# A change to a kernel

A Trainium2 kernel in raw Bass. Each change is traced through the code before it is run; then its result is given, and at the end why.

## The inputs

From the reference program:

~~~python
D_MODEL = 2048
BATCH = 1
SEQ = 256
DEPTH = 2
DIFF_HEADS = 6
DIFF_HD = 64
DIFF_VD = 2 * DIFF_HD
GLA_HEADS = 4
GLA_DK = 64
GLA_DV = 128
GLA_GATE_RANK = 16
GLA_TAU = 16.0
GLA_CHUNK = 64
MLA_HEADS = 6
MLA_Q_RANK = 512
MLA_KV_RANK = 256
MLA_NOPE = 128
MLA_ROPE = 64
MLA_VD = 128
ROPE_THETA = 10000.0
D_FF = 5632
Q_BLOCK = 128
EPS = 1e-6
IN_SPLIT_SIZES = (
    DIFF_HEADS * 2 * DIFF_HD,
    DIFF_HEADS * 2 * DIFF_HD,
    DIFF_HEADS * DIFF_VD,
    GLA_HEADS * GLA_DK,
    GLA_HEADS * GLA_DK,
    GLA_HEADS * GLA_DV,
    GLA_GATE_RANK,
    GLA_HEADS * GLA_DV,
    MLA_Q_RANK,
    MLA_KV_RANK,
    MLA_ROPE,
)
IN_COLS = sum(IN_SPLIT_SIZES)
MIX_WIDTH = DIFF_HEADS * DIFF_VD + GLA_HEADS * GLA_DV + MLA_HEADS * MLA_VD
kernel_name = "hybrid_diffattn_gla_mla_parallel_heads"
_drawn_inputs = setup_inputs
def setup_inputs(seed: int = 0) -> dict:
    key = jax.random.key(seed)
    ks = jax.random.split(key, 24)
    f32 = jnp.float32
    def w(k, shape, fan_in):
        return jax.random.normal(k, shape, f32) * (fan_in ** -0.5)
    def gain(k, shape):
        return 1.0 + 0.02 * jax.random.normal(k, shape, f32)
    return {
        "x": jax.random.normal(ks[0], (BATCH, SEQ, D_MODEL), f32),
        "positions": jnp.broadcast_to(jnp.arange(SEQ, dtype=jnp.int32), (BATCH, SEQ)),
        "attn_norm": gain(ks[1], (DEPTH, D_MODEL)),
        "w_in": w(ks[2], (DEPTH, D_MODEL, IN_COLS), D_MODEL),
        "diff_lambda_q1": 0.1 * jax.random.normal(ks[3], (DEPTH, DIFF_HD), f32),
        "diff_lambda_k1": 0.1 * jax.random.normal(ks[4], (DEPTH, DIFF_HD), f32),
        "diff_lambda_q2": 0.1 * jax.random.normal(ks[5], (DEPTH, DIFF_HD), f32),
        "diff_lambda_k2": 0.1 * jax.random.normal(ks[6], (DEPTH, DIFF_HD), f32),
        "diff_subln": gain(ks[7], (DEPTH, DIFF_VD)),
        "gla_gate_w": w(ks[8], (DEPTH, GLA_GATE_RANK, GLA_HEADS * GLA_DK), GLA_GATE_RANK),
        "gla_gate_b": 0.01 * jax.random.normal(ks[9], (DEPTH, GLA_HEADS * GLA_DK), f32),
        "gla_norm": gain(ks[10], (DEPTH, GLA_DV)),
        "mla_q_norm": gain(ks[11], (DEPTH, MLA_Q_RANK)),
        "mla_w_q_b": w(ks[12], (DEPTH, MLA_Q_RANK, MLA_HEADS * (MLA_NOPE + MLA_ROPE)), MLA_Q_RANK),
        "mla_kv_norm": gain(ks[13], (DEPTH, MLA_KV_RANK)),
        "mla_w_kv_b": w(ks[14], (DEPTH, MLA_KV_RANK, MLA_HEADS * (MLA_NOPE + MLA_VD)), MLA_KV_RANK),
        "w_out": w(ks[15], (DEPTH, MIX_WIDTH, D_MODEL), MIX_WIDTH),
        "ffn_norm": gain(ks[16], (DEPTH, D_MODEL)),
        "w_gate": w(ks[17], (DEPTH, D_MODEL, D_FF), D_MODEL),
        "w_up": w(ks[18], (DEPTH, D_MODEL, D_FF), D_MODEL),
        "w_down": w(ks[19], (DEPTH, D_FF, D_MODEL), D_FF),
        "final_norm": gain(ks[20], (D_MODEL,)),
    }
def setup_inputs(seed=0):
    import zlib
    import numpy as np
    out = dict(_drawn_inputs(seed))
    spreads = {}
    factors = {'diff_subln': 4.107,
     'gla_gate_b': 8.0,
     'gla_norm': 6.468,
     'mla_q_norm': 8.0,
     'mla_kv_norm': 8.0,
     'ffn_norm': 2.921,
     'final_norm': 2.873}
    for name, (base, spread) in spreads.items():
        noise = np.random.default_rng([zlib.crc32(name.encode()), seed]).standard_normal(out[name].shape)
        drawn = base * np.exp(spread * noise) if base else spread * noise
        out[name] = __import__('jax').numpy.asarray(drawn.astype(out[name].dtype))
    for name, factor in factors.items():
        out[name] = (out[name] * factor).astype(out[name].dtype)
    return out
~~~

## The kernel

This version passes the check below. Parts that the changes do not touch are left out, as marked.

~~~python
from contextlib import ExitStack
import numpy as np
import concourse.bass as bass
from concourse import mybir
F32 = mybir.dt.float32
F32R = mybir.dt.float32r
U8 = mybir.dt.uint8
I32 = mybir.dt.int32
ALU = mybir.AluOpType
ACT = mybir.ActivationFunctionType
AX = mybir.AxisListType
P = 128
D_MODEL, SEQ, DEPTH = 2048, 256, 2
DIFF_HEADS, DIFF_HD, DIFF_VD = 6, 64, 128
GLA_HEADS, GLA_DK, GLA_DV, GLA_RANK, GLA_TAU = 4, 64, 128, 16, 16.0
MLA_HEADS, MLA_Q_RANK, MLA_KV_RANK, MLA_NOPE, MLA_ROPE, MLA_VD = 6, 512, 256, 128, 64, 128
ROPE_THETA, D_FF, EPS = 10000.0, 5632, 1e-6
NT = SEQ // P
KT = D_MODEL // P
FT = D_FF // P
NCH = 512
FF_CHUNKS = D_FF // NCH
LEAD = 3
C_DV = 2 * DIFF_HEADS * 2 * DIFF_HD
C_GQ = C_DV + DIFF_HEADS * DIFF_VD
C_GK = C_GQ + GLA_HEADS * GLA_DK
C_GV = C_GK + GLA_HEADS * GLA_DK
C_GR = C_GV + GLA_HEADS * GLA_DV
# ... lines 29 to 40 left out
MLA_PAIRS = MLA_HEADS // 2
U_LATE = U_MLA + 2 * MLA_PAIRS
# ... lines 43 to 50 stand in the diff
X_ADDS = ADDS * (1 + FF_CHUNKS)
QUADS = UNITS // 4
# ... lines 53 to 57 left out
LEVELS = [64, 32, 16, 8, 4, 2, 1, 0]
# ... lines 59 to 67 left out
SCORE_BANK = [4, 5, 5, 6, 6, 6]
# ... lines 69 to 76 left out
    at = {}
# ... lines 78 to 107 left out
    for n, kt in MIX_AT:
# ... lines 109 to 135 left out
def bank_rounds():
    used = {b: 0 for b in (4, 5, 6, 7)}
    of = {}
    def take(layer, key, banks):
        of[layer, key] = {}
        for b in banks:
            of[layer, key][b] = used[b]
            used[b] += 1
    for layer in range(DEPTH):
        for r in range(KT // 2):
            take(layer, ("norm1", r), [norm_bank(layer, "norm1", r)])
        for n in sorted(HOOKS):
            for step in HOOKS[n]:
                if step[0] in BANKS_OF:
# ... lines 150 to 158 stand in the diff
ARENA = 22528
A_PD = 0
# ... lines 161 to 178 left out
assert A_END <= ARENA
K_ID, K_INV, K_LAM, K_END = 0, P, P + MLA_ROPE // 2, P + MLA_ROPE // 2 + 2 * DEPTH
# ... lines 181 to 191 stand in the diff
            final_norm, consts, levels, causal, out):
    with ExitStack() as ctx:
        def sem(name):
            return ctx.enter_context(nc.semaphore(name))
        def sb(name, shape, dt):
            return ctx.enter_context(nc.sbuf_tensor(name, shape, dt))
# ... lines 198 to 204 left out
        def arena(name, shape, dt, word):
            return place(name, shape, dt, arena_at + 4 * word)
# ... lines 207 to 233 left out
        lam_prod = arena("lam_prod", [P, 2 * DIFF_HD], F32, A_CROSS)
        ones = arena("ones", [P, SEQ], F32, A_CROSS)
        e = [arena(f"e{i}", [P, 3 * P], F32, at) for i, at in enumerate((A_E1, A_E2, A_ATT, A_ATT + 3 * P))]
        pt = [arena(f"pt{i}", [P, 3 * P], F32, at) for i, at in enumerate((A_PT, A_KL, A_KL + 3 * P))]
# ... lines 238 to 246 stand in the diff
        row_sb = place("row_sb", [P, W_END], F32, g_at)
        gw_sb = place("gw_sb", [GLA_RANK, GLA_HEADS * GLA_DK], F32, g_at + 4 * W_END)
# ... lines 249 to 256 left out
        act_sb = place("act_sb", [P, NT, NCH], F32, g_at)
        resid = sb("resid", [P, NT, D_MODEL], F32)
        stage = [place(f"stage{i}", [P, 4 * NCH], F32, stage_at + 16 * NCH * i) for i in range(4)]
        w_lo = [place(f"w_lo{i}", [P, 4 * NCH], F32R, stage_at + 16 * NCH * i) for i in range(4)]
        w_hi = [sb(f"w_hi{i}", [P, 4 * NCH], F32R) for i in range(4)]
# ... lines 262 to 272 left out
        rstd_x = sb("rstd_x", [P, NT], F32)
# ... lines 274 to 279 left out
        bank = [ctx.enter_context(nc.psum_tensor(f"bank{i}", [P, NCH], F32)) for i in range(8)]
        full = [sem(f"full{s}") for s in range(4)]
# ... lines 282 to 284 left out
        full_x, hi_made_x, lo_made_x = sem("full_x"), sem("hi_made_x"), sem("lo_made_x")
        hi_made = [sem(f"hi_made{s}") for s in range(4)]
        lo_made = [sem(f"lo_made{s}") for s in range(4)]
        used = [sem(f"used{s}") for s in range(4)]
        acc_out_act = [sem(f"acc_out_act{p}") for p in range(2)]
        acc_out_vec = [sem(f"acc_out_vec{p}") for p in range(2)]
        bank_full = {b: sem(f"bank_full{b}") for b in (4, 5, 6, 7)}
        bank_free = {b: sem(f"bank_free{b}") for b in (4, 5, 6, 7)}
# ... lines 293 to 295 left out
        squared = sem("squared")
        x_added = sem("x_added")
        down_made = sem("down_made")
        ms_made, rstd_made = sem("ms_made"), sem("rstd_made")
        xn_act, xn_vec, gain_taken = sem("xn_act"), sem("xn_vec"), sem("gain_taken")
        xt_hi_made = sem("xt_hi_made")
        m_squared, qa_scaled = sem("m_squared"), sem("qa_scaled")
        qa_hi_made = sem("qa_hi_made")
        roped, krt_cleared = sem("roped"), sem("krt_cleared")
        gate_neg, gate_ln, gate_silu = sem("gate_neg"), sem("gate_ln"), sem("gate_silu")
        span_made, decay_made, level_made = sem("span_made"), sem("decay_made"), sem("level_made")
        gla_mixed, diff_mixed = sem("gla_mixed"), sem("diff_mixed")
# ... lines 308 to 314 stand in the diff
        def e_of(j):
            return (e[j % 2],) if j < MLA_HEADS else e[2 * (j % 2):2 * (j % 2) + 2]
        def mixed(kt):
# ... lines 318 to 325 left out
            return p2[:, t, col - C_GQ:col - C_GQ + n]
        def projected(t, col, n):
# ... lines 328 to 333 stand in the diff
                c, kts = EARLY_UNITS[n]
                return len(kts), EARLY[c][1]
# ... lines 336 to 342 left out
        def _(sp):
            def load_x(c):
                part = slice(c * NCH, (c + 1) * NCH)
# ... lines 346 to 369 left out
            for layer in range(DEPTH):
                def quad(n):
                    return layer * QUADS + n // 4
# ... lines 373 to 401 left out
                def load_gate_up(n0, turn, f):
                    for i in range(8):
                        w = w_gate if i < 4 else w_up
                        load(quad(n0 + i) + turn, n0 + i,
                             halves_of(w, layer, range(4 * (i % 4), 4 * (i % 4) + 4), f * NCH, NCH))
                def load_down(n0, turn, f, chunks=range(4)):
                    for c in chunks:
# ... lines 409 to 419 stand in the diff
                    continue
                for half in range(2):
                    rows_ = slice((FF_CHUNKS - 1) * NCH + half * 2 * P, (FF_CHUNKS - 1) * NCH + (half + 1) * 2 * P)
# ... lines 423 to 425 left out
            sp.wait_ge(act_made, DEPTH * FF_CHUNKS * NT)
            sp.dma_start(last_gain[:, :], final_norm.to_broadcast([P, D_MODEL])).then_inc(setup_in, 16)
            halves_of_row = slice(0, D_MODEL // 2), slice(D_MODEL // 2, D_MODEL)
            for t in range(NT):
                for half, made in zip(halves_of_row, (xn_vec, xn_act)):
                    sp.wait_ge(made, t + 1)
# ... lines 432 to 434 left out
        def _(pe):
# ... lines 436 to 439 left out
            for layer in range(DEPTH):
                def need(s, per_layer, k):
                    pe.wait_ge(s, layer * per_layer + k)
# ... lines 443 to 453 left out
                def unit(n, kts, parity, operand, first, last, turn=0, norm=None, midway=()):
# ... lines 455 to 461 left out
                    for i, kt in enumerate(kts):
# ... lines 463 to 484 left out
                        for t in range(NT):
                            acc = bank[2 * parity + t][:, 0:cols]
# ... lines 487 to 490 left out
                            mm = pe.matmul(acc, b, wh[:, i, :], start=False, stop=last and i == len(kts) - 1)
                    mm.then_inc(used[s], 1)
                def normed(kt):
                    return xt_hi, xt_lo, kt
# ... lines 495 to 501 stand in the diff
                        need(acc_out_vec[parity], R_OUT, r)
                    else:
                        need(x_added, X_ADDS, ADDS + NT * (2 * (r - 1 - R_OUT) + parity + 1))
                def norm_turn(which, rounds, at=None):
                    at = layer if at is None else at
                    for r in rounds:
                        if at == 0 and which == "norm1":
                            pe.wait_ge(x_in[r // 2], 16)
                        else:
                            pe.wait_ge(x_added, at * X_ADDS + NT * (r // 2 + 1) + (ADDS if which == "norm2" else 0))
# ... lines 512 to 514 left out
                        for i in range(2):
                            for t in range(NT):
                                kt = 2 * r + i
# ... lines 518 to 724 left out
                for pair in range(2):
                    for i in range(8):
                        if i < 2:
                            acc_taken(i, R_OUT + pair)
                        if pair == 0 and i % 2 == 0:
                            for kt0 in {kt - kt % 2 for kt in OUT_KT[i // 2]}:
                                copied(("mix_turn", kt0), mix_bank(kt0))
                        n = U_OUT + 8 * pair + i
# ... lines 733 to 779 stand in the diff
                        s = n % 4
                        hi, lo = w_hi[s], w_lo[s]
                        if last and c == 3:
                            hi, lo = w_hi_x, w_lo_x
                            pe.wait_ge(lo_made_x, 1)
                        else:
# ... lines 786 to 812 stand in the diff
            count = [0]
            def link(ins):
                count[0] += 1
                ins.then_inc(act_chain, 1)
                return count[0]
# ... lines 818 to 821 left out
            def round_unit(quad, n):
                s = n % 4
                kts, cols = unit_shape(n)
                act.wait_ge(full[s], made(quad, n) * 32)
                act.activation(w_hi[s][:, 0:kts * cols], stage[s][:, 0:kts * cols], ACT.Copy).then_inc(hi_made[s], 1)
# ... lines 827 to 831 left out
            for layer in range(DEPTH):
                count[0] = 0
                def need(s, per_layer, k):
                    act.wait_ge(s, layer * per_layer + k)
# ... lines 836 to 987 left out
                for n in range(U_FF):
# ... lines 989 to 995 left out
                    if (1 if layer == 0 else 0) <= n < U_FF - LEAD + 1:
                        round_unit(layer * QUADS + (n + LEAD) // 4, n + LEAD)
# ... lines 998 to 1035 stand in the diff
                        round_unit(layer * QUADS + n // 4, n)
                        if c >= 2:
# ... lines 1038 to 1042 left out
                half = slice(D_MODEL // 2, D_MODEL)
# ... lines 1044 to 1057 left out
                def need(s, per_layer, k):
                    pool.wait_ge(s, layer * per_layer + k)
# ... lines 1060 to 1080 left out
        def _(vec):
            count = [0]
            def rest_of_unit(quad, n):
                s = n % 4
                kts, cols = unit_shape(n)
                vec.wait_ge(hi_made[s], made(quad, n))
                vec.tensor_tensor(w_lo[s][:, 0:kts * cols], stage[s][:, 0:kts * cols],
                                  w_hi[s][:, 0:kts * cols].bitcast(F32), ALU.subtract).then_inc(lo_made[s], 1)
# ... lines 1089 to 1097 left out
            for layer in range(DEPTH):
                count[0] = 0
                def need(s, per_layer, k):
                    vec.wait_ge(s, layer * per_layer + k)
                def link(ins):
                    count[0] += 1
                    ins.then_inc(vec_chain, 1)
                    need(vec_chain, VEC_LINKS, count[0])
# ... lines 1106 to 1377 left out
                def diff_scale(g):
                    need(rstd_made, len(POW), POW[f"diff{g}"] + 1)
                    for t in range(NT):
# ... lines 1381 to 1384 left out
                        ins = vec.tensor_tensor(o, o, w, ALU.mult)
# ... lines 1386 to 1404 left out
                def add_to_resid(c, parity, n):
                    complete(n)
                    for t in range(NT):
                        part = resid[:, t, c * NCH:(c + 1) * NCH]
# ... lines 1409 to 1412 left out
                for n in range(U_FF):
# ... lines 1414 to 1422 left out
                            steps[name](arg)
# ... lines 1424 to 1462 stand in the diff
                        need(down_made, 4, c + 1)
                    else:
                        complete(n)
                    part = resid[:, t, c * NCH:(c + 1) * NCH]
                    vec.tensor_tensor(part, bank[LAST_BANK[layer == DEPTH - 1][t, c][0]][:, :], part, ALU.add)\
                       .then_inc(x_added, 1)
# ... lines 1469 to 1476 left out
                def finish(t):
# ... lines 1478 to 1484 left out
                    vec.tensor_tensor(xn[:, t, halves_of_row[1]], resid[:, t, halves_of_row[1]],
                                      last_gain[:, halves_of_row[1]], ALU.mult).then_inc(gain_taken, 1)
                    vec.wait_ge(rstd_made, DEPTH * len(POW) + t + 1)
                    vec.scalar_tensor_tensor(xn[:, t, halves_of_row[0]], resid[:, t, halves_of_row[0]], rstd_x[:, t:t + 1],
                                             last_gain[:, halves_of_row[0]], ALU.mult, ALU.mult).then_inc(xn_vec, 1)
                def finish_down():
                    for t in range(NT):
                        for c in range(4):
# ... lines 1493 to 1507 stand in the diff
                else:
# ... lines 1509 to 1522 left out
    for layer in range(DEPTH):
        first = 0.8 - 0.6 * np.exp(-0.3 * layer)
# ... lines 1525 to 1551 left out
~~~

## The check

Each version is built for the chip and then run in the instruction-level simulator with its race detector on. The run must end, and the outputs must be finite and agree with the reference within bounds. A version can fail by a data race, a semaphore race, a deadlock, NaN or inf, wrong values, a read of memory that it has not written, or a refusal by the build. The simulator fills memory that was never written with NaN and refuses most reads of bytes that still belong to an earlier tile. The race detector takes semaphore waits and drains, with what follows from them, as order. Queue order serves between TensorE's matmuls and transposes, except in the row-tile case below; on another engine it does not order a compute instruction's write after an earlier compute instruction's read, whatever the distance. It also counts as data races, when nothing orders them, two engines on one PSUM bank and 32-partition quadrant, reads included; two matmuls from different row tiles of one tiling mode into one bank and quadrant; and two Pool instructions in which different Q7 cores both read or both write the same 16 partitions, the cores being counted from each operand's start partition. A wait on an engine's compute instruction covers its earlier compute instructions. Most reads of SBUF or PSUM bytes last written under another tensor's name are refused, padding included.

## Change 1, to the kernel above

~~~diff
--- before.py
+++ after.py
@@ -43,8 +43,10 @@
 U_OUT = U_LATE + 4 * len(LATE)
 U_FF = U_OUT + 4 * (D_MODEL // NCH)
 BODY = 8 + D_MODEL // NCH
-U_BODY = U_FF + 8
-U_PEEL = U_BODY + BODY * (FF_CHUNKS - 2)
+U_SECOND = U_FF + 8
+U_BODY = U_SECOND + BODY
+FIRST_SET = 2
+U_PEEL = U_BODY + BODY * (FF_CHUNKS - 1 - FIRST_SET)
 U_LAST = U_PEEL + BODY
 UNITS = U_LAST + D_MODEL // NCH
 ADDS = NT * (D_MODEL // NCH)
@@ -150,9 +152,6 @@
                     take(layer, step, BANKS_OF[step[0]](step[1]))
         for r in range(KT // 2):
             take(layer, ("norm2", r), [norm_bank(layer, "norm2", r)])
-        take(layer, ("ff_turn", 0), [6, 7])
-        for b in (6, 7):
-            used[b] += FF_CHUNKS - 1
     return of
 ROUND = bank_rounds()
 POW = {"norm1": 0, "mla": 1, "gla": 2, "diff0": 3, "diff1": 4, "norm2": 5}
@@ -181,11 +180,13 @@
 G_ATTN, G_FFN, G_QA, G_KVA, G_BIAS, G_END = 0, KT, 2 * KT, 2 * KT + 4, 2 * KT + 6, 2 * KT + 8
 W_SUB, W_GLA, W_LAM, W_END = 0, P, 2 * P, 2 * P + 4 * DIFF_HD
 NEG = -1e30
-ACT_LINKS, VEC_LINKS = 9, 65
+ACT_LINKS, VEC_LINKS = 9, 68
+SET_CHUNKS = FF_CHUNKS - FIRST_SET
+DOWN_BANKS = (4, 6), (5, 7), (4, 6), (5, 7)
+TURN_BANKS = (4, 6), (0, 1)
 LAST_ORDER = [[(t, c) for c in range(4) for t in range(NT)], [(t, c) for t in range(NT) for c in range(4)]]
-LAST_BANK = [{(t, c): (2 * (2, 0, 1, 2)[c] + t, *((-1, 6), (-1, 4), (-1, 8), (0, 2))[c]) for c in range(4) for t in range(NT)},
-             {(0, 0): (4, -1, 6), (0, 1): (5, -1, 6), (0, 2): (0, -1, 6), (0, 3): (1, -1, 6),
-              (1, 0): (2, -1, 8), (1, 1): (3, -1, 8), (1, 2): (0, 0, 3), (1, 3): (1, 0, 4)}]
+LAST_BANK = [{(t, c): (2 * (c % 2) + t, *((-1, 6), (-1, 6), (0, 2), (0, 4))[c]) for c in range(4) for t in range(NT)},
+             {(t, c): ((0, 1, 2, 3), (4, 6, 5, 7))[t][c:c + 1] + (-1, 8 if t and c > 1 else 6) for c in range(4) for t in range(NT)}]
 TWO_PI = [int(2 * np.pi * 2 ** n) / 2 ** n - int(2 * np.pi * 2 ** (n - 7)) / 2 ** (n - 7) for n in (4, 11, 18, 25, 32)]
 ROUNDER = 12582912.0
 def program(nc, x, positions, w_in, w_q_b, w_kv_b, w_out, w_gate, w_up, w_down, gate_w, gains, rows,
@@ -238,9 +239,17 @@
         xn = arena("xn", [P, NT, D_MODEL], F32, 16 * SEQ)
         f_hi = [arena(f"f_hi{i}", [P, 4, SEQ], F32R, 4 * SEQ * (2 * i)) for i in range(2)]
         f_lo = [arena(f"f_lo{i}", [P, 4, SEQ], F32R, 4 * SEQ * (2 * i + 1)) for i in range(2)]
-        stage_x = arena("stage_x", [P, 4 * NCH], F32, 32 * SEQ)
-        w_lo_x = arena("w_lo_x", [P, 4 * NCH], F32R, 32 * SEQ)
-        w_hi_x = arena("w_hi_x", [P, 4 * NCH], F32R, 40 * SEQ)
+        xs_hi = arena("xs_hi", [P, 4, 4, P], F32R, 16 * SEQ)
+        xs_lo = arena("xs_lo", [P, 4, 4, P], F32R, 24 * SEQ)
+        xs = arena("xs", [P, 4, 4, P], F32, 24 * SEQ)
+        kept = [arena(f"kept{i}", [P, NCH], F32, 32 * SEQ + NCH * i) for i in range(5)]
+        sums = [arena(f"sums{i}", [P, 3, NCH], F32, 42 * SEQ + 3 * NCH * i) for i in range(2)]
+        sums_lo = [arena(f"sums_lo{i}", [P, 3, NCH], F32R, 42 * SEQ + 3 * NCH * i) for i in range(2)]
+        sums_hi = [arena(f"sums_hi{i}", [P, 3, NCH], F32R, 54 * SEQ + 3 * NCH * i) for i in range(2)]
+        x_whole = arena("x_whole", [P, 8, SEQ], F32, 54 * SEQ)
+        stage_x = arena("stage_x", [P, 4 * NCH], F32, 66 * SEQ)
+        w_lo_x = arena("w_lo_x", [P, 4 * NCH], F32R, 66 * SEQ)
+        w_hi_x = arena("w_hi_x", [P, 4 * NCH], F32R, 74 * SEQ)
         xt_hi = place("xt_hi", [P, KT, SEQ], F32R, xt_at)
         xt_lo = place("xt_lo", [P, KT, SEQ], F32R, xt_at + 4 * KT * SEQ)
         last_gain = place("last_gain", [P, D_MODEL], F32, xt_at)
@@ -308,7 +317,12 @@
         masked, exped, probs_made = sem("masked"), sem("exped"), sem("probs_made")
         sums_inverted = sem("sums_inverted")
         lam_dot, lam_exp = sem("lam_dot"), sem("lam_exp")
-        silu_made, act_made, ft_hi_made = sem("silu_made"), sem("act_made"), sem("ft_hi_made")
+        silu_made, act_made = sem("silu_made"), sem("act_made")
+        turned, ft_hi_made, ft_lo_made = sem("turned"), sem("ft_hi_made"), sem("ft_lo_made")
+        xs_raw, xs_hi_made, xs_made = sem("xs_raw"), sem("xs_hi_made"), sem("xs_made")
+        sum_chain, sums_made, raw_hi_made = sem("sum_chain"), sem("sums_made"), sem("raw_hi_made")
+        first_kept, combined, combine_chain = sem("first_kept"), sem("combined"), sem("combine_chain")
+        gate_made, up_made = sem("gate_made"), sem("up_made")
         positions_made, angles, waves = sem("positions_made"), sem("angles"), sem("waves")
         act_chain, vec_chain = sem("act_chain"), sem("vec_chain")
         stored = sem("stored")
@@ -328,6 +342,10 @@
             return pd[:, t, col:col + n] if col < C_GQ else p2c(t, col, n)
         def made(quad, n):
             return quad + 1 - (n % 4 < 2)
+        def in_set(n):
+            return U_BODY <= n < U_LAST and (n - U_BODY) % BODY < 8 and n % 2 == 0
+        def set_index(n):
+            return (n - U_BODY) // BODY * 4 + (n - U_BODY) % BODY // 2
         def unit_shape(n):
             n %= UNITS
             if n < U_MLA:
@@ -409,11 +427,27 @@
                         load(quad(n0 + c) + turn, n0 + c,
                              [w_down[layer, bass.ds(f * NCH + half * 2 * P, 2 * P), c * NCH:(c + 1) * NCH]
                               for half in range(2)])
+                def load_sets(n0, turn, f):
+                    for i in range(8):
+                        n, m = n0 + i, i // 2
+                        s = n % 4
+                        sp.wait_ge(used[s], quad(n) + turn + 1)
+                        view = stage[s][:, :].rearrange("p (b n) -> p b n", b=4)
+                        for w, at in ((w_gate, 0), (w_up, 2)):
+                            if in_set(n):
+                                src = w[layer, m * P:(m + 8) * P, bass.ds(f * NCH, NCH)]\
+                                    .rearrange("(h k p) n -> p h k n", h=2, k=4)[:, :, 0, :]
+                            else:
+                                src = w[layer, (8 + 2 * m) * P:(10 + 2 * m) * P, bass.ds(f * NCH, NCH)]\
+                                    .rearrange("(k p) n -> p k n", p=P)
+                            sp.dma_start(view[:, at:at + 2, :], src).then_inc(full[s], 16)
                 load_gate_up(U_FF, 0, 0)
-                with sp.Fori(1, FF_CHUNKS - 1) as f:
-                    load_gate_up(U_BODY, 3 * f - 3, f)
-                    load_down(U_BODY + 8, 3 * f - 3, f - 1)
-                load_gate_up(U_PEEL, 0, FF_CHUNKS - 1)
+                load_gate_up(U_SECOND, 0, 1)
+                load_down(U_SECOND + 8, 0, 0)
+                with sp.Fori(FIRST_SET, FF_CHUNKS - 1) as f:
+                    load_sets(U_BODY, 3 * f - 3 * FIRST_SET, f)
+                    load_down(U_BODY + 8, 3 * f - 3 * FIRST_SET, f - 1)
+                load_sets(U_PEEL, 0, FF_CHUNKS - 1)
                 load_down(U_PEEL + 8, 0, FF_CHUNKS - 2)
                 if layer < DEPTH - 1:
                     load_down(U_LAST, 0, FF_CHUNKS - 1, range(4))
@@ -495,7 +529,7 @@
                 def acc_taken(parity, r):
                     if r == 0:
                         if layer:
-                            need(x_added, X_ADDS, NT * (2 + parity))
+                            need(x_added, X_ADDS, NT * (3 + parity))
                         return
                     if r <= R_OUT:
                         need(acc_out_act[parity], R_OUT, r)
@@ -733,47 +767,98 @@
                         unit(n, OUT_KT[i // 2], i % 2, mixed, i < 2, i >= 6)
                         hook(n)
                 norm_turn("norm2", range(KT // 4))
-                def ff_turn(f):
+                def ff_turn(f, banks):
                     pe.wait_ge(act_made, layer * (FF_CHUNKS * NT) + NT * f + NT)
-                    for b in (6, 7):
-                        pe.wait_ge(bank_free[b], ROUND[layer, ("ff_turn", 0)][b] + f + 1)
+                    for half, b in enumerate(banks):
                         for i in range(2):
                             for t in range(NT):
-                                j = 2 * (b - 6) + i
+                                j = 2 * half + i
                                 mm = transpose(bank[b][:, i * SEQ + t * P:i * SEQ + (t + 1) * P],
                                                act_sb[:, t, j * P:(j + 1) * P])
-                        mm.then_inc(bank_full[b], 1)
+                        mm.then_inc(turned, 1)
+                def hidden_in(f):
+                    pe.wait_ge(ft_lo_made, layer * (2 * FF_CHUNKS) + 2 * f + 2)
                 def added(f, n):
                     pe.wait_ge(x_added, layer * X_ADDS + 2 * ADDS + f * ADDS + n)
-                def gate_up(f, n0, turn=0):
+                def gate_up(f, n0):
                     for half in range(2):
                         if n0 == U_FF:
                             acc_taken(half, R_FF)
                         else:
                             pe.wait_ge((silu_made, act_made)[half], layer * (FF_CHUNKS * NT) + NT * f)
-                            added(f - 2, 4 + 4 * half)
                         for u in range(4):
                             unit(n0 + 4 * half + u, range(4 * u, 4 * u + 4), half, normed, u == 0, u == 3,
-                                 turn=turn, norm="norm2" if n0 == U_FF and half == 0 else None)
+                                 norm="norm2" if n0 == U_FF and half == 0 else None)
                             if n0 == U_FF and half == 0 and u == 0:
                                 norm_turn("norm2", range(KT // 4, KT // 2))
                             if half == 0 and u == 1 and n0 != U_FF:
-                                ff_turn(f - 1)
-                def down(f, c, n0, turn=0):
+                                ff_turn(f - 1, TURN_BANKS[0])
+                def blocks(x, n=4):
+                    return x[:, :].rearrange("p (b n) -> p b n", b=n)
+                def product(b, x, w, start, stop):
+                    pe.matmul(bank[b][:, :], x[0], w[0], start=start, stop=False)
+                    pe.matmul(bank[b][:, :], x[0], w[1], start=False, stop=False)
+                    return pe.matmul(bank[b][:, :], x[1], w[0], start=False, stop=stop)
+                def token(t, kt):
+                    return tuple(x[:, kt, t * P:(t + 1) * P] for x in (xt_hi, xt_lo))
+                def set_unit(n, q, f, turn):
+                    s = n % 4
+                    pe.wait_ge(lo_made[s], made(layer * QUADS + n // 4, n) + turn)
+                    raw = [(blocks(w_hi[s])[:, b, :], blocks(w_lo[s])[:, b, :]) for b in range(4)]
+                    summed = [(sums_hi[s // 2][:, b, :], sums_lo[s // 2][:, b, :]) for b in range(3)]
+                    mixed_x = [(xs_hi[:, b, q, :], xs_lo[:, b, q, :]) for b in range(4)]
+                    if q == 0:
+                        pe.wait_ge(act_made, layer * (FF_CHUNKS * NT) + NT * f)
+                        pe.wait_ge(xs_made, layer + 1)
+                    product(0, token(0, q), raw[0], q == 0, False)
+                    product(1, mixed_x[3], raw[2], q == 0, False)
+                    product(2, token(1, q), summed[2], q == 0, False)
+                    if q == 0:
+                        added(f - 2, 8)
+                    product(7, mixed_x[0], summed[1], q == 0, q == 3)
+                    product(5, mixed_x[2], summed[0], q == 0, q == 3)
+                    if q == 0:
+                        hidden_in(f - 1)
+                    product(4, token(0, q + 4), raw[1], q == 0, q == 3)
+                    product(6, mixed_x[1], raw[3], q == 0, q == 3).then_inc(used[s], 1)
+                def pair_unit(n, m, turn):
+                    s = n % 4
+                    pe.wait_ge(lo_made[s], made(layer * QUADS + n // 4, n) + turn)
+                    for i in range(2):
+                        for t in range(NT):
+                            for part in range(2):
+                                b = 2 * part + i
+                                mm = product(2 * t + part, token(t, 8 + 2 * m + i),
+                                             (blocks(w_hi[s])[:, b, :], blocks(w_lo[s])[:, b, :]),
+                                             2 * t + part == 3 and m + i == 0, m == 3 and i == 1)
+                    mm.then_inc(used[s], 1)
+                def gate_up_sets(f, n0, turn=0):
+                    for i in range(8):
+                        if i % 2 == 0:
+                            set_unit(n0 + i, i // 2, f, turn)
+                        else:
+                            pair_unit(n0 + i, i // 2, turn)
+                def down(f, c, n0, turn=0, after_set=True):
                     if c == 0:
-                        for b in (6, 7):
-                            pe.wait_ge(bank_free[b], ROUND[layer, ("ff_turn", 0)][b] + f + 2)
-                        added(f - 1, 6)
-                    elif c == 2:
-                        added(f, 2)
+                        hidden_in(f)
+                        if after_set:
+                            pe.wait_ge(first_kept, layer * SET_CHUNKS + f + 2 - FIRST_SET)
+                            pe.wait_ge(combined, layer * (2 * SET_CHUNKS) + 2 * (f + 1 - FIRST_SET) + 1)
+                    elif c == 1:
+                        if after_set:
+                            pe.wait_ge(combined, layer * (2 * SET_CHUNKS) + 2 * (f + 1 - FIRST_SET) + 2)
                     else:
-                        pe.wait_ge(silu_made if c == 1 else act_made, layer * (FF_CHUNKS * NT) + NT * (f + 2))
-                    def hidden(k):
-                        return f_hi[0], f_lo[0], k
-                    unit(n0 + c, range(4), (2, 0, 2, 1)[c], hidden, True, True, turn=turn)
+                        added(f, 2 * c - 2)
+                    n = n0 + c
+                    s = n % 4
+                    pe.wait_ge(lo_made[s], made(layer * QUADS + n // 4, n) + turn)
+                    for k in range(4):
+                        for t in range(NT):
+                            mm = product(DOWN_BANKS[c][t], tuple(x[0][:, k, t * P:(t + 1) * P] for x in (f_hi, f_lo)),
+                                         (blocks(w_hi[s])[:, k, :], blocks(w_lo[s])[:, k, :]), k == 0, k == 3)
+                    mm.then_inc(used[s], 1)
                 def last_down(f):
-                    for b in (6, 7):
-                        pe.wait_ge(bank_free[b], ROUND[layer, ("ff_turn", 0)][b] + f + 2)
+                    hidden_in(f)
                     last = layer == DEPTH - 1
                     for t, c in LAST_ORDER[last]:
                         n = U_LAST + c
@@ -786,27 +871,30 @@
                             pe.wait_ge(lo_made[s], made(layer * QUADS + n // 4, n))
                         b, was, k = LAST_BANK[last][t, c]
                         added(f + was, k)
-                        acc = bank[b][:, :]
-                        wh = hi[:, :].rearrange("p (k n) -> p k n", n=NCH)
-                        wl = lo[:, :].rearrange("p (k n) -> p k n", n=NCH)
                         for k in range(4):
-                            a, b = (x[1][:, k, t * P:(t + 1) * P] for x in (f_hi, f_lo))
-                            pe.matmul(acc, a, wh[:, k, :], start=k == 0, stop=False)
-                            pe.matmul(acc, a, wl[:, k, :], start=False, stop=False)
-                            mm = pe.matmul(acc, b, wh[:, k, :], start=False, stop=k == 3)
+                            mm = product(b, tuple(x[1][:, k, t * P:(t + 1) * P] for x in (f_hi, f_lo)),
+                                         (blocks(hi)[:, k, :], blocks(lo)[:, k, :]), k == 0, k == 3)
                         mm.then_inc(used[s] if t else down_made, 1)
                         if not last and t == 1 and c >= 2:
+                            added(f - 1, 8)
                             norm_turn("norm1", range(2 * c - 4, 2 * c - 2), layer + 1)
                 gate_up(0, U_FF)
-                with pe.Fori(1, FF_CHUNKS - 1) as f:
-                    gate_up(f, U_BODY, 3 * f - 3)
+                gate_up(1, U_SECOND)
+                for c in range(4):
+                    down(0, c, U_SECOND + 8, after_set=False)
+                added(0, 6)
+                ff_turn(1, TURN_BANKS[0])
+                with pe.Fori(FIRST_SET, FF_CHUNKS - 1) as f:
+                    gate_up_sets(f, U_BODY, 3 * f - 3 * FIRST_SET)
                     for c in range(4):
-                        down(f - 1, c, U_BODY + 8, 3 * f - 3)
-                gate_up(FF_CHUNKS - 1, U_PEEL)
+                        down(f - 1, c, U_BODY + 8, 3 * f - 3 * FIRST_SET)
+                    added(f - 1, 6)
+                    ff_turn(f, TURN_BANKS[0])
+                gate_up_sets(FF_CHUNKS - 1, U_PEEL)
                 for c in range(4):
                     down(FF_CHUNKS - 2, c, U_PEEL + 8)
                     if c == 1:
-                        ff_turn(FF_CHUNKS - 1)
+                        ff_turn(FF_CHUNKS - 1, TURN_BANKS[1])
                 last_down(FF_CHUNKS - 1)
         @block.scalar
         def _(act):
@@ -998,38 +1086,72 @@
                     if n >= U_OUT and (n - U_OUT) % 8 >= 6 and n < U_FF - 1:
                         squares_of(2 * ((n - U_OUT) // 8) + (n - U_OUT) % 2, ADDS)
                 norm2()
-                def ff_turn(f, to):
-                    for b in (6, 7):
-                        act.wait_ge(bank_full[b], ROUND[layer, ("ff_turn", 0)][b] + f + 1)
-                        dst = f_hi[to][:, 2 * (b - 6):2 * (b - 6) + 2, :].rearrange("p a b -> p (a b)")
+                def ff_turn(f, banks, to):
+                    for half, b in enumerate(banks):
+                        act.wait_ge(turned, layer * (2 * FF_CHUNKS) + 2 * f + half + 1)
+                        dst = f_hi[to][:, 2 * half:2 * half + 2, :].rearrange("p a b -> p (a b)")
                         act.activation(dst, bank[b][:, :], ACT.Copy).then_inc(ft_hi_made, 1)
-                def gate_up(f, n0, turn=0):
+                def prepare(n, turn=0, sets=0, between=None):
+                    quad = layer * QUADS + n // 4 + turn
+                    if not in_set(n):
+                        round_unit(quad, n)
+                        return
+                    s = n % 4
+                    act.wait_ge(full[s], made(quad, n) * 32)
+                    act.activation(w_hi[s][:, 0:3 * NCH], stage[s][:, 0:3 * NCH], ACT.Copy).then_inc(raw_hi_made, 1)
+                    if between:
+                        between()
+                    act.wait_ge(sums_made, layer * (4 * SET_CHUNKS) + set_index(n) + 1 + sets)
+                    act.activation(w_hi[s][:, 3 * NCH:], stage[s][:, 3 * NCH:], ACT.Copy)
+                    act.activation(sums_hi[s // 2][:, :, :], sums[s // 2][:, :, :], ACT.Copy).then_inc(hi_made[s], 1)
+                def gate_up(f, n0):
                     for i in range(8):
-                        round_unit(layer * QUADS + (n0 + i + LEAD) // 4 + turn, n0 + i + LEAD)
+                        prepare(n0 + i + LEAD)
                         if i == 1 and n0 != U_FF:
-                            ff_turn(f - 1, 0)
+                            ff_turn(f - 1, TURN_BANKS[0], 0)
                         if i == 3:
                             if n0 == U_FF:
                                 need(rstd_made, len(POW), POW["norm2"] + 1)
-                            act.wait_ge(used[3], layer * QUADS + (n0 + 3) // 4 + 2 + turn)
+                            act.wait_ge(used[3], layer * QUADS + (n0 + 3) // 4 + 2)
                             for t in range(NT):
                                 act.activation(act_sb[:, t, :], bank[t][:, :], ACT.Silu, scale=rstd_x[:, t:t + 1])\
                                    .then_inc(silu_made, 1)
+                        if i == 5 and n0 == U_FF:
+                            act.wait_ge(xs_raw, layer + 1)
+                            act.activation(xs_hi[:, :, :, :], xs[:, :, :, :], ACT.Copy).then_inc(xs_hi_made, 1)
+                def gate_up_sets(f, n0, turn=0, sets=0):
+                    for i in range(8):
+                        if i == 7:
+                            act.wait_ge(used[2], layer * QUADS + (n0 + 6) // 4 + 2 + turn)
+                            act.activation(kept[0][:, :], bank[4][:, :], ACT.Copy).then_inc(first_kept, 1)
+                        prepare(n0 + i + LEAD, turn, sets)
+                def silus(f):
+                    for t in range(NT):
+                        act.wait_ge(gate_made, layer * (SET_CHUNKS * NT) + NT * (f - FIRST_SET) + t + 1)
+                        act.activation(act_sb[:, t, :], kept[2 * t][:, :], ACT.Silu, scale=rstd_x[:, t:t + 1])\
+                           .then_inc(silu_made, 1)
+                def down(f, n0, turn=0, sets=0, after_set=True):
+                    for c in range(4):
+                        if c == 0 and after_set:
+                            silus(f + 1)
+                        prepare(n0 + c + LEAD, turn, sets,
+                                (lambda: ff_turn(f + 1, TURN_BANKS[0], 0)) if c == 3 else None)
                 gate_up(0, U_FF)
-                with act.Fori(1, FF_CHUNKS - 1) as f:
-                    gate_up(f, U_BODY, 3 * f - 3)
-                    for c in range(4):
-                        n = U_BODY + 8 + c + LEAD
-                        round_unit(layer * QUADS + n // 4 + 3 * f - 3, n)
-                gate_up(FF_CHUNKS - 1, U_PEEL)
+                gate_up(1, U_SECOND)
+                down(0, U_SECOND + 8, after_set=False)
+                with act.Fori(FIRST_SET, FF_CHUNKS - 1) as f:
+                    gate_up_sets(f, U_BODY, 3 * f - 3 * FIRST_SET, 4 * f - 4 * FIRST_SET)
+                    down(f - 1, U_BODY + 8, 3 * f - 3 * FIRST_SET, 4 * f - 4 * FIRST_SET)
+                gate_up_sets(FF_CHUNKS - 1, U_PEEL)
                 for c in range(4):
-                    n = U_PEEL + 8 + c + LEAD
+                    if c == 0:
+                        silus(FF_CHUNKS - 1)
                     if c == 1 and layer == DEPTH - 1:
                         act.wait_ge(full_x, 32)
                         act.activation(w_hi_x[:, :], stage_x[:, :], ACT.Copy).then_inc(hi_made_x, 1)
-                    round_unit(layer * QUADS + n // 4, n)
+                    prepare(U_PEEL + 8 + c + LEAD)
                     if c == 1:
-                        ff_turn(FF_CHUNKS - 1, 1)
+                        ff_turn(FF_CHUNKS - 1, TURN_BANKS[1], 1)
                 if layer < DEPTH - 1:
                     for c in range(4):
                         n = U_LAST + c + LEAD
@@ -1424,39 +1546,114 @@
                     if (1 if layer == 0 else 0) <= n < U_FF - LEAD + 1:
                         rest_of_unit(layer * QUADS + (n + LEAD) // 4, n + LEAD)
                 norm2()
-                def ff_turn(f, to):
-                    for b in (6, 7):
-                        vec.wait_ge(bank_full[b], ROUND[layer, ("ff_turn", 0)][b] + f + 1)
-                        vec.wait_ge(ft_hi_made, layer * (2 * FF_CHUNKS) + 2 * f + b - 5)
-                        at = slice(2 * (b - 6), 2 * (b - 6) + 2)
+                def ff_turn(f, banks, to):
+                    for half, b in enumerate(banks):
+                        vec.wait_ge(turned, layer * (2 * FF_CHUNKS) + 2 * f + half + 1)
+                        vec.wait_ge(ft_hi_made, layer * (2 * FF_CHUNKS) + 2 * f + half + 1)
+                        at = slice(2 * half, 2 * half + 2)
                         vec.tensor_tensor(f_lo[to][:, at, :].rearrange("p a b -> p (a b)"), bank[b][:, :],
                                           f_hi[to][:, at, :].rearrange("p a b -> p (a b)").bitcast(F32), ALU.subtract)\
-                           .then_inc(bank_free[b], 1)
-                def gate_up(f, n0, turn=0):
+                           .then_inc(ft_lo_made, 1)
+                def prepare(n, turn=0, sets=0, between=None):
+                    quad = layer * QUADS + n // 4 + turn
+                    if not in_set(n):
+                        rest_of_unit(quad, n)
+                        return
+                    s = n % 4
+                    k = layer * (4 * SET_CHUNKS) + set_index(n) + sets
+                    w, x = stage[s][:, :].rearrange("p (b n) -> p b n", b=4), sums[s // 2]
+                    vec.wait_ge(full[s], made(quad, n) * 32)
+                    vec.tensor_tensor(x[:, 0:2, :], w[:, 1:3, :], w[:, 3:4, :].to_broadcast([P, 2, NCH]), ALU.add)\
+                       .then_inc(sum_chain, 1)
+                    vec.wait_ge(sum_chain, 2 * k + 1)
+                    vec.tensor_tensor(w[:, 3, :], x[:, 0, :], w[:, 2, :], ALU.add).then_inc(sum_chain, 1)
+                    vec.wait_ge(sum_chain, 2 * k + 2)
+                    vec.tensor_tensor(x[:, 2, :], w[:, 3, :], w[:, 0, :], ALU.add).then_inc(sums_made, 1)
+                    if between:
+                        between()
+                    vec.wait_ge(sums_made, k + 1)
+                    vec.wait_ge(raw_hi_made, k + 1)
+                    vec.tensor_tensor(w_lo[s][:, 0:3 * NCH], stage[s][:, 0:3 * NCH], w_hi[s][:, 0:3 * NCH].bitcast(F32),
+                                      ALU.subtract)
+                    vec.wait_ge(hi_made[s], made(quad, n))
+                    vec.tensor_tensor(w_lo[s][:, 3 * NCH:], stage[s][:, 3 * NCH:], w_hi[s][:, 3 * NCH:].bitcast(F32),
+                                      ALU.subtract)
+                    vec.tensor_tensor(sums_lo[s // 2][:, :, :], x[:, :, :], sums_hi[s // 2][:, :, :].bitcast(F32),
+                                      ALU.subtract).then_inc(lo_made[s], 1)
+                def mixed_tokens():
+                    link(vec.tensor_tensor(x_whole[:, :, :], xt_hi[:, 0:8, :].bitcast(F32), xt_lo[:, 0:8, :].bitcast(F32),
+                                           ALU.add))
+                    part = {(t, h): x_whole[:, 4 * h:4 * h + 4, t * P:(t + 1) * P] for t in range(NT) for h in range(2)}
+                    link(vec.tensor_tensor(xs[:, 0, :, :], part[1, 1], part[0, 1], ALU.subtract))
+                    link(vec.tensor_tensor(xs[:, 1, :, :], part[1, 0], xs[:, 0, :, :], ALU.subtract))
+                    vec.tensor_tensor(xs[:, 2, :, :], part[1, 1], part[1, 0], ALU.subtract)
+                    vec.tensor_tensor(xs[:, 3, :, :], part[0, 0], xs[:, 1, :, :], ALU.subtract).then_inc(xs_raw, 1)
+                def gate_up(f, n0):
                     for i in range(8):
-                        rest_of_unit(layer * QUADS + (n0 + i + LEAD) // 4 + turn, n0 + i + LEAD)
+                        prepare(n0 + i + LEAD)
                         if i == 1 and n0 != U_FF:
-                            ff_turn(f - 1, 0)
+                            ff_turn(f - 1, TURN_BANKS[0], 0)
+                        if i == 4 and n0 == U_FF:
+                            mixed_tokens()
+                        if i == 6 and n0 == U_FF:
+                            vec.wait_ge(xs_raw, layer + 1)
+                            vec.wait_ge(xs_hi_made, layer + 1)
+                            vec.tensor_tensor(xs_lo[:, :, :, :], xs[:, :, :, :], xs_hi[:, :, :, :].bitcast(F32), ALU.subtract)\
+                               .then_inc(xs_made, 1)
                         if i == 7:
                             if n0 == U_FF:
                                 need(rstd_made, len(POW), POW["norm2"] + 1)
-                            vec.wait_ge(used[3], layer * QUADS + (n0 + 7) // 4 + 2 + turn)
+                            vec.wait_ge(used[3], layer * QUADS + (n0 + 7) // 4 + 2)
                             for t in range(NT):
                                 vec.wait_ge(silu_made, layer * (FF_CHUNKS * NT) + f * NT + t + 1)
                                 vec.scalar_tensor_tensor(act_sb[:, t, :], bank[2 + t][:, :], rstd_x[:, t:t + 1],
                                                          act_sb[:, t, :], ALU.mult, ALU.mult)\
                                    .then_inc(act_made, 1)
-                def down(c, n0, turn=0):
+                def combine(f, n0, turn):
+                    k = layer * SET_CHUNKS + f - FIRST_SET
+                    vec.wait_ge(used[2], layer * QUADS + (n0 + 6) // 4 + 2 + turn)
+                    vec.wait_ge(first_kept, k + 1)
+                    first, both, gate1, up0, up1 = kept[0], kept[1], kept[2], kept[3], kept[4]
+                    vec.tensor_tensor(both[:, :], bank[6][:, :], first[:, :], ALU.subtract).then_inc(combined, 1)
+                    vec.wait_ge(combined, 2 * k + 1)
+                    vec.tensor_tensor(gate1[:, :], bank[7][:, :], both[:, :], ALU.add).then_inc(combine_chain, 1)
+                    vec.tensor_tensor(up0[:, :], bank[5][:, :], both[:, :], ALU.add)
+                    vec.wait_ge(combine_chain, k + 1)
+                    vec.tensor_tensor(up1[:, :], bank[5][:, :], gate1[:, :], ALU.add).then_inc(combined, 1)
+                def activate(f, n0, turn):
+                    k = layer * SET_CHUNKS + f - FIRST_SET
+                    vec.wait_ge(used[3], layer * QUADS + (n0 + 7) // 4 + 2 + turn)
+                    vec.wait_ge(combined, 2 * k + 2)
+                    vec.tensor_tensor(kept[0][:, :], bank[0][:, :], kept[0][:, :], ALU.add).then_inc(gate_made, 1)
+                    vec.tensor_tensor(kept[2][:, :], bank[2][:, :], kept[2][:, :], ALU.subtract).then_inc(gate_made, 1)
+                    vec.tensor_tensor(kept[3][:, :], bank[1][:, :], kept[3][:, :], ALU.add)
+                    vec.tensor_tensor(kept[4][:, :], bank[3][:, :], kept[4][:, :], ALU.add).then_inc(up_made, 1)
+                    vec.wait_ge(up_made, k + 1)
+                    for t in range(NT):
+                        vec.wait_ge(silu_made, layer * (FF_CHUNKS * NT) + f * NT + t + 1)
+                        vec.scalar_tensor_tensor(act_sb[:, t, :], kept[3 + t][:, :], rstd_x[:, t:t + 1], act_sb[:, t, :],
+                                                 ALU.mult, ALU.mult).then_inc(act_made, 1)
+                def gate_up_sets(f, n0, turn=0, sets=0):
+                    for i in range(8):
+                        if i == 7:
+                            combine(f, n0, turn)
+                        prepare(n0 + i + LEAD, turn, sets)
+                def add_down(c, n0, turn=0):
                     n = n0 + c
                     vec.wait_ge(used[n % 4], layer * QUADS + n // 4 + 2 + turn)
                     for t in range(NT):
                         part = resid[:, t, c * NCH:(c + 1) * NCH]
-                        vec.tensor_tensor(part, bank[2 * (2, 0, 2, 1)[c] + t][:, :], part, ALU.add).then_inc(x_added, 1)
-                    if n == U_PEEL + 9 and layer == DEPTH - 1:
-                        vec.wait_ge(hi_made_x, 1)
-                        vec.tensor_tensor(w_lo_x[:, :], stage_x[:, :], w_hi_x[:, :].bitcast(F32), ALU.subtract)\
-                           .then_inc(lo_made_x, 1)
-                    rest_of_unit(layer * QUADS + (n + LEAD) // 4 + turn, n + LEAD)
+                        vec.tensor_tensor(part, bank[DOWN_BANKS[c][t]][:, :], part, ALU.add).then_inc(x_added, 1)
+                def down(f, n0, turn=0, sets=0, after_set=True):
+                    def between():
+                        add_down(3, n0, turn)
+                        ff_turn(f + 1, TURN_BANKS[0], 0)
+                    for c in range(4):
+                        if c == 0 and after_set:
+                            activate(f + 1, n0 - 8, turn)
+                        if c:
+                            add_down(c - 1, n0, turn)
+                        prepare(n0 + c + LEAD, turn, sets, between if c == 3 else None)
                 def add_last(t, c):
                     n = U_LAST + c
                     if t == 0:
@@ -1493,15 +1690,25 @@
                             add_last(t, c)
                         finish(t)
                 gate_up(0, U_FF)
-                with vec.Fori(1, FF_CHUNKS - 1) as f:
-                    gate_up(f, U_BODY, 3 * f - 3)
-                    for c in range(4):
-                        down(c, U_BODY + 8, 3 * f - 3)
-                gate_up(FF_CHUNKS - 1, U_PEEL)
+                gate_up(1, U_SECOND)
+                down(0, U_SECOND + 8, after_set=False)
+                with vec.Fori(FIRST_SET, FF_CHUNKS - 1) as f:
+                    gate_up_sets(f, U_BODY, 3 * f - 3 * FIRST_SET, 4 * f - 4 * FIRST_SET)
+                    down(f - 1, U_BODY + 8, 3 * f - 3 * FIRST_SET, 4 * f - 4 * FIRST_SET)
+                gate_up_sets(FF_CHUNKS - 1, U_PEEL)
                 for c in range(4):
-                    down(c, U_PEEL + 8)
-                    if c == 1:
-                        ff_turn(FF_CHUNKS - 1, 1)
+                    if c == 0:
+                        activate(FF_CHUNKS - 1, U_PEEL, 0)
+                    else:
+                        add_down(c - 1, U_PEEL + 8)
+                    if c == 1 and layer == DEPTH - 1:
+                        vec.wait_ge(hi_made_x, 1)
+                        vec.tensor_tensor(w_lo_x[:, :], stage_x[:, :], w_hi_x[:, :].bitcast(F32), ALU.subtract)\
+                           .then_inc(lo_made_x, 1)
+                    if c == 2:
+                        ff_turn(FF_CHUNKS - 1, TURN_BANKS[1], 1)
+                    prepare(U_PEEL + 8 + c + LEAD)
+                add_down(3, U_PEEL + 8)
                 assert count[0] == VEC_LINKS, count[0]
                 if layer < DEPTH - 1:
                     last_down()
~~~

### Trace

1. The hunks in order.
   - Constants: `U_SECOND`, `FIRST_SET = 2`, `U_BODY`, `U_PEEL`.
   - `bank_rounds`: the `ff_turn` rounds go.
   - `VEC_LINKS` 68, `DOWN_BANKS`, `TURN_BANKS`, `LAST_BANK`.
   - Arena: `xs*`, `kept`, `sums*`, `x_whole`; `stage_x` and its parts move.
   - Semaphores: `turned`, `ft_lo_made`, `sum_chain`, `combined` and others.
   - `in_set`, `set_index`; SP `load_sets`; `acc_taken` threshold.
   - PE: `set_unit`, `pair_unit`, `down`, `last_down`.
   - ACT and Vector: `prepare`, `silus`, `mixed_tokens`, `combine`, `activate`, `add_down`, and the outer sequences.

2. Units. The old `U_PEEL` was U_FF+8+12·9 = U_FF+116; the new one is U_FF+20+12·8 = U_FF+116. `UNITS` is unchanged. The loop runs f=2..9 with turn 3f-6 = 0..21, eight trips of three quads.

3. Is the algebra right? Call the token/half blocks A00, A01, A10, A11 and the weight blocks G0, G1, U0, U1, held in stage blocks 0..3 (gate at 0, up at 2). Vector makes s0=G1+U1, s1=U0+U1, block 3=G1+U1+U0=S, s2=S+G0. Also xs0=A11-A01, xs1=A10-xs0, xs2=A11-A10, xs3=A00-xs1.
   - gate0: bank0+bank4 = A00·G0+A01·G1.
   - gate1: bank2-kept2 = A10(S+G0)-(xs0·s1+xs1·S-A01·G1). A10 leaves G0, A11 leaves S-s1=G1, A01 leaves s1-S+G1=0.
   - up0: xs3·U0+xs2·s0+xs1·S-A01·G1 = A00·U0+A01·U1.
   - up1: kept4 = xs2·s0+xs0·s1+xs1·S-A01·G1 = A10·U0+A11·U1.

   Pair units add kt 8..15 into banks 2t+part, matching gate0, up0, gate1, up1. `rstd_x` is applied only afterwards, per token, so mixing tokens is harmless. All values agree.

4. Loads. For even n, rows m·128..(m+8)·128 with `h=2, k=4` and `[:, :, 0, :]` give k-tiles m and m+4; `set_unit` uses `token(0, q)` and `token(0, q + 4)`. For odd n, rows (8+2m)·128 give two tiles, matching `8 + 2 * m + i`. The greatest row is 16·128, in bounds. Each unit posts 2·16 on `full`, as waited for.

5. Set counters. `down(0)` prepares U_BODY (c=1, index 0) and U_BODY+2 (c=3, index 1). Trip f=2 prepares offsets 4, 6, 12, 14: indices 2, 3, 4, 5. Trip f=9 has offset 28: 30..33. The peel gives 34, 35. The total of 36 equals 4·SET_CHUNKS. `U_LAST` is outside `in_set`. `between` is always given to a set unit (offset 14), so it is always called.

6. Vector's set chain. Op 1 reads blocks 1..3 and writes sums 0..1; op 2 overwrites block 3 after `sum_chain` 2k+1; op 3 waits 2k+2. ACT copies blocks 0..2 meanwhile, disjoint from block 3, and takes block 3 after `sums_made`. Does `w_lo[s]` overwrite `stage[s]` too soon? `vec.wait_ge(sums_made, k + 1)` and `raw_hi_made` cover every reader of blocks 0..2, and `hi_made` covers block 3 and sums. Reads are still under the names `stage` and `sums`. Reuse of sums in unit n+4 waits `full`, which SP issues only after `used` of unit n. Closed.

7. Arena words: xs_hi 4096-6144, xs_lo 6144-8192, kept 8192-10752, sums 10752-13824, sums_hi 13824-16896, stage_x 16896-18944, w_hi_x to 20992, below 22528. `x_whole` 13824-15872 lies under sums_hi; ACT writes sums_hi only after waiting `xs_raw`. `xn` at 4096-8192 lies on xs, but `finish` comes after the PE has finished all sets.

8. `mixed_tokens` at Vector's i=4 reads `xt_lo`; who orders the latest writes? The unit U_FF+7 just prepared waited `hi_made[3]`, hence ACT's `full[3]`, hence SP's `used[3]` for U_FF+3, whose matmuls on normed kt 12..15 need all turns. That chain covers kt 0..7, as far as the printed part of `unit` shows its `norm` wait. Three `link` calls make 65+3=68. xs[3] reads xs[1] after its link; `xs_lo` waits `xs_raw` and `xs_hi_made`, and the PE waits `xs_made`.

9. Banks, chunks 0 and 1. `ff_turn(0)` uses 4, 6 after the norm2 rounds, already consumed by gate_up(0). `down(0,0)` waits two `ft_lo_made`; c=1 takes 5, 7; c=2 waits added(0,2); c=3 waits added(0,4). Then added(0,6) frees 4, 6 for `ff_turn(1)`. ACT writes `f_hi[0]` after `turned`, which covers the earlier down matmuls of the PE.

10. Banks, trip f=2 and on. Banks 0..3 wait `act_made` ≥ 2f; 7 and 5 wait added(f-2,8); 4 and 6 wait `hidden_in(f - 1)`. Each bank starts once: 0, 1, 2 at q=0, bank 3 in the first pair unit, the others at q=0. The Trainium skill (PSUM) says the first matmul of a group clears the whole bank's bits; each bank holds one group, so nothing else is cleared. After `used[2]` of unit 6, ACT reads bank 4 and Vector 6, 7, 5, while the PE is on 0..3. `down(f-1,0)` waits `first_kept` = f-1 and `combined` = 2(f-2)+1; c=1 waits 2(f-2)+2. All three engines stay on separate banks.

11. `kept` reuse. ACT's next write of kept[0] follows its own silu read: is queue order relied on? No: ACT waits `used[2]`, the PE waited `act_made`, Vector waited `silu_made`. Vector's kept[3], kept[4] rewrites follow their reads by `act_made`, PE, `used[2]`. kept[1] is covered by `combined` 2k+2. Each Vector operation has at most one PSUM input.

12. Deadlock, loop end. Vector adds c0, c1, c2 (x_added 6), makes the sums of the next unit, then in `between` adds c3 and waits `turned`. The PE's c3 needs added 4 and the unit prepared at c=0; its turn needs added 6 and `act_made`, both already given. ACT's hi copy comes after `raw_hi_made`, needing only `full`. No cycle. At c=0 ACT's silu waits `gate_made`, which Vector posts before waiting for silu.

13. Peel. down(9,0), down(9,1), then `ff_turn(10)` on 0, 1 after `act_made` 22. ACT turns after preparing U_LAST, whose slot is freed by c=0. Vector turns at c=2, after `add_down(1)`, which the PE's c=3 needs. `hidden_in(10)` waits 22. Layer 0: c=0 on 0,1; c=1 on 2,3; c=2 waits added(10,2); c=3 added(10,4). `added(f - 1, 8)` frees 4..7 for norm1 turns. Layer 1's `NT * (3 + parity)` = 6 or 8 matches c=2 and c=3. The last layer: t=1 takes 4, 6 after 6 adds and 5, 7 after 8.

14. Removed waits: the `bank_free` waits in `down` and `last_down` are replaced by `ft_lo_made`, and the rounds leave both the count and the increments, so later `ROUND` numbers agree. The bodies of `load`, `norm_turn` and `unit_shape` are left out; nothing printed contradicts the use made of them.

15. Weighing. No fault stands. The riskiest access is the reuse of banks 4..7 between set products, turns and down products; it is closed by the `first_kept` and `combined` waits in `down`, with `hidden_in` and `added` in `set_unit`. Next is `mixed_tokens` reading `xt_lo` on the engine queue, closed by the unit-7 chain. The remaining doubt sits in left-out lines and in accuracy, where the split products keep near-fp32 precision. The forecast is a pass.

Verdict before the run: it passes the check (chance of passing: 85 in 100).

### Result

The version failed with a data race.

~~~text
RaceCondition: Single-core race (core 0)
READ(resid) without proper synchronization with prior op WRITE(resid) which is DVE instruction #1871, but this READ is only synchronized with DVE instructions through #1870.
Prior Instruction I-12192 : DVE TensorTensor wait:S[used3]>=100 out=[dt.float32@resid_set+1536:[[4096, 128], [1, 512]]] in=[dt.float32@bank5_set:[[512, 128], [1, 512]], dt.float32@resid_set+1536:[[4096, 128], [1, 512]]] op=AluOpType.add  update:S[x_added]++1
Current Instruction I-12201 : DVE TensorTensor wait:S[down_made]>=8 out=[dt.float32@resid_set+1536:[[4096, 128], [1, 512]]] in=[dt.float32@bank3_set:[[512, 128], [1, 512]], dt.float32@resid_set+1536:[[4096, 128], [1, 512]]] op=AluOpType.add  update:S[x_added]++1
~~~

## Trying a fix

The message names two Vector adds on `resid` t=0, c=3. The prior one, waiting `used3` ≥ 100 and reading bank 5, is the first add of `add_down(3, U_PEEL + 8)` in layer 1, the seventh `x_added` of chunk 9. The current one, waiting `down_made` ≥ 8 and reading bank 3, is product (0, 3) of `last_down`. The changed `LAST_BANK` gives (0, 3) the pair (-1, 6), so the PE orders `down_made` 8 after six adds only. Through 1870 fits the last operation of `prepare(U_LAST + 2)`, which the PE meets through `lo_made`. The change set the fault off by moving `add_down(3, ...)` behind that `prepare`; before, `rest_of_unit` followed the adds and covered them. Product (0, 3) takes `lo_made_x`, given earlier still. The PE must wait for eight adds at (0, 3). Layer 0's c=3 waits `added(f, 4)`, and (1, 3) waits 8 already.

~~~diff
--- before.py
+++ after.py
@@ -187,5 +187,5 @@
 LAST_ORDER = [[(t, c) for c in range(4) for t in range(NT)], [(t, c) for t in range(NT) for c in range(4)]]
 LAST_BANK = [{(t, c): (2 * (c % 2) + t, *((-1, 6), (-1, 6), (0, 2), (0, 4))[c]) for c in range(4) for t in range(NT)},
-             {(t, c): ((0, 1, 2, 3), (4, 6, 5, 7))[t][c:c + 1] + (-1, 8 if t and c > 1 else 6) for c in range(4) for t in range(NT)}]
+             {(t, c): ((0, 1, 2, 3), (4, 6, 5, 7))[t][c:c + 1] + (-1, 8 if c > 2 - t else 6) for c in range(4) for t in range(NT)}]
 TWO_PI = [int(2 * np.pi * 2 ** n) / 2 ** n - int(2 * np.pi * 2 ** (n - 7)) / 2 ** (n - 7) for n in (4, 11, 18, 25, 32)]
 ROUNDER = 12582912.0
~~~

With `c > 2 - t`, only (0, 3) changes, from 6 to 8, so `down_made` 8 follows both adds of c=3. Those adds need only `used` from the PE's `down(9, 3)`, issued before `last_down`, and Vector runs them before its own last products, so no cycle arises. No count or space changes. The remaining risk is another fault behind this one, in `finish` or the left-out lines, or in accuracy; a pass is likely. Chance of passing: 86 in 100.

The patched version passed the check.

The run bears out the arithmetic: (0, 3) with threshold 8 passes; the version was not run on a chip. The patch cures the fault with a real order. Threshold 7 would cover the reported t=0 add; 8 also waits for t=1. It gives up the start of product (0, 3) before Vector's c=3 adds. That `prepare(U_LAST + 2)` ends at 1870 agrees with the printed order: in the peel it stands directly before `add_down(3, U_PEEL + 8)`, whose first add is 1871.

## Why change 1 failed

The deciding rule comes from the check: on Vector, queue order does not order two accesses to the same bytes, only semaphore waits and drains, with what follows from them, do. A wait on the PE's `down_made` carries back to Vector only what the PE itself had waited for. Before the change, the `lo_made` of U_LAST+2 came after the c=3 adds and carried them along.

On a chip the Trainium skill (VectorE) measures stale same-engine reads only between adjacent operations, and says one intervening operation removes them. Here the t=1 add and the adds for c=0..2 lie between, so only the checker objects by that measurement; the chip case is not run.

The trace in hindsight. Step 13 went wrong. It listed the last layer's thresholds only as permission to reuse PSUM banks: "t=1 takes 4, 6 after 6 adds and 5, 7 after 8". It never asked who orders `vec.tensor_tensor(part, ...)` in `add_last`, as `finish_down` calls it, after the same `part` written by `add_down(3, U_PEEL + 8)`. Step 12 noted that Vector in the loop now adds c3 late, after making the sums of the next unit, but drew only a deadlock conclusion. Step 15's "No fault stands" is false for the same reason: it weighs bank reuse and `xt_lo` but not the repeated adds into `resid`.

The printed code showed it: the removed `down` ended with `rest_of_unit(...)` behind its two adds, the new peel ends with `add_down(3, U_PEEL + 8)` behind the last `prepare`, and `LAST_BANK` prints the threshold of each product. The patched version raises the one threshold that step 13 should have compared with the number of the add.

To carry over. When a change moves a write on an engine other than TensorE behind the last instruction whose semaphore another engine awaits, trace for each later access to the same bytes, in every layer's order, which wait or drain covers the earlier write; a threshold chosen for bank reuse need not answer that.
